# A change to a kernel

A Trainium2 kernel in raw Bass. Each change is traced through the code before it is run; then its result is given, and at the end why.

## The inputs

From the reference program:

~~~python
D_MODEL = 1024
BATCH = 1
SEQ = 512
DEPTH = 2
CHUNK = 64
N_META = 16
HEAD_DIM = 64
N_Q_HEADS = D_MODEL // HEAD_DIM
N_KV_HEADS = N_Q_HEADS // 4
GROUP = N_Q_HEADS // N_KV_HEADS
WINDOW = 128
WINDOW_CHUNKS = WINDOW // CHUNK
CONV_CH = D_MODEL
CONV_K = 31
D_FF = ((8 * D_MODEL // 3 + 127) // 128) * 128
Q_W = N_Q_HEADS * HEAD_DIM
KV_W = N_KV_HEADS * HEAD_DIM
P_IN = 2 * CONV_CH + Q_W + 2 * KV_W + 2 * D_MODEL
EPS = 1e-6
NEG = -1e30
kernel_name = "hybrid_conformer_swa_sink_meta"
_drawn_inputs = setup_inputs
def setup_inputs(seed: int = 0) -> dict:
    key = jax.random.key(seed)
    ks = jax.random.split(key, 24)
    nrm = lambda k, shape, s: jax.random.normal(k, shape, jnp.float32) * s
    gain = lambda k, shape: 1.0 + nrm(k, shape, 0.05)
    return {
        "x": nrm(ks[0], (BATCH, SEQ, D_MODEL), 1.0),
        "meta_tokens": nrm(ks[1], (N_META, D_MODEL), 1.0),
        "ffn1_norm": gain(ks[2], (DEPTH, D_MODEL)),
        "ffn1_w_in": nrm(ks[3], (DEPTH, D_MODEL, 2 * D_FF), D_MODEL ** -0.5),
        "ffn1_w_out": nrm(ks[4], (DEPTH, D_FF, D_MODEL), D_FF ** -0.5),
        "mix_norm": gain(ks[5], (DEPTH, D_MODEL)),
        "w_in": nrm(ks[6], (DEPTH, D_MODEL, P_IN), D_MODEL ** -0.5),
        "gate_bias": nrm(ks[7], (DEPTH, 2 * D_MODEL), 0.02),
        "conv_w": nrm(ks[8], (DEPTH, CONV_K, CONV_CH), CONV_K ** -0.5),
        "conv_b": nrm(ks[9], (DEPTH, CONV_CH), 0.02),
        "conv_ln_g": gain(ks[10], (DEPTH, CONV_CH)),
        "conv_ln_b": nrm(ks[11], (DEPTH, CONV_CH), 0.02),
        "conv_w_out": nrm(ks[12], (DEPTH, CONV_CH, D_MODEL), CONV_CH ** -0.5),
        "q_norm": gain(ks[13], (DEPTH, HEAD_DIM)),
        "k_norm": gain(ks[14], (DEPTH, HEAD_DIM)),
        "attn_sinks": nrm(ks[15], (DEPTH, N_Q_HEADS), 0.5),
        "attn_w_out": nrm(ks[16], (DEPTH, Q_W, D_MODEL), Q_W ** -0.5),
        "w_out": nrm(ks[17], (DEPTH, D_MODEL, D_MODEL), D_MODEL ** -0.5),
        "ffn2_norm": gain(ks[18], (DEPTH, D_MODEL)),
        "ffn2_w_in": nrm(ks[19], (DEPTH, D_MODEL, 2 * D_FF), D_MODEL ** -0.5),
        "ffn2_w_out": nrm(ks[20], (DEPTH, D_FF, D_MODEL), D_FF ** -0.5),
    }
def setup_inputs(seed=0):
    import zlib
    import numpy as np
    out = dict(_drawn_inputs(seed))
    spreads = {}
    factors = {'gate_bias': 8.0,
     'conv_b': 3.191,
     'conv_ln_b': 6.589,
     'q_norm': 8.0,
     'k_norm': 8.0,
     'attn_sinks': 8.0}
    for name, (base, spread) in spreads.items():
        noise = np.random.default_rng([zlib.crc32(name.encode()), seed]).standard_normal(out[name].shape)
        drawn = base * np.exp(spread * noise) if base else spread * noise
        out[name] = __import__('jax').numpy.asarray(drawn.astype(out[name].dtype))
    for name, factor in factors.items():
        out[name] = (out[name] * factor).astype(out[name].dtype)
    return out
~~~

## The kernel

This version passes the check below. Parts that the changes do not touch are left out, as marked.

~~~python
from contextlib import ExitStack
import concourse.bass as bass
from concourse import mybir
F32, F32R = mybir.dt.float32, mybir.dt.float32r
ACT = mybir.ActivationFunctionType
ALU = mybir.AluOpType
AX = mybir.AxisListType
P = 128
DEPTH, D, SEQ, META = 2, 1024, 512, 16
CHUNK, HD, CONV_K = 64, 64, 31
FF = 2816
NT = META + SEQ
# ... lines 13 to 19 stand in the diff
PAD = CHUNK - META
WIN = 2 * CHUNK
NEG = -1e30
EPS = 1e-6
O_B, O_Q = D, 2 * D
O_K = O_Q + NQ * HD
O_V = O_K + NKV * HD
O_GA = O_V + NKV * HD
O_GB = O_GA + D
R_FFN1, R_MIX, R_FFN2, R_CB, R_LG, R_LB, R_GA, R_GB, R_CW = range(9)
ROWS = R_CW + CONV_K
TB_GATE, TB_CONV = R_GA * DEPTH, R_CW * DEPTH
A, B, GA, GB = "a", "b", "ga", "gb"
FILL = [
    [(A, 0), (B, 0), (A, 1), (B, 1), (A, 2), (B, 2), (A, 3), (B, 3)],
    [(GA, 0), (GB, 0), (GA, 1), (GB, 1), (A, 4), (B, 4), (A, 5), (B, 5)],
# ... lines 36 to 54 stand in the diff
T_IN2 = T_MO + KD
T_OUT2 = T_IN2 + 2 * KF
NOUT = T_OUT2 + KD
NPOS = 1 + NCH
SB = 3
# ... lines 60 to 64 left out
def tap_order():
    order, active, left = [], [0], {j: 0 for j in range(KD)}
    nxt = 1
    while active:
# ... lines 69 to 73 left out
        if nxt < KD and (len(order) >= TAPS[5] + TAPS[6] if nxt == 1 else len(active) < 2):
            active.append(nxt)
            nxt += 1
    return order
ORDER = tap_order()
STEP_OF = {tap: n + 1 for n, tap in enumerate(ORDER)}
def tok0(pos):
# ... lines 81 to 88 stand in the diff
        def sb(name, shape, dt=F32, at=ctx):
            return at.enter_context(nc.sbuf_tensor(name, shape, dt))
        def sem(name):
# ... lines 92 to 99 stand in the diff
        prm = sb("prm", [P, KD, DEPTH * ROWS])
        lp = sb("lp", [P, KD, ROWS])
        gnext = sb("gnext", [P, KD])
        qk = sb("qk", [HD, 4])
        gkq = sb("gkq", [HD, DEPTH])
# ... lines 105 to 112 left out
        eps1, eps64, halves = sb("eps1", [P, 1]), sb("eps64", [P, 1]), sb("halves", [P, 2])
        ffn = ExitStack()
        hh, hl = sb("hh", [P, KF, NT], F32R, ffn), sb("hl", [P, KF, NT], F32R, ffn)
# ... lines 116 to 118 left out
        ah, al = sb("ah", [P, KD, NT], F32R, mix), sb("al", [P, KD, NT], F32R, mix)
# ... lines 120 to 122 left out
        kn = sb("kn", [P, PAD + NT], at=mix)
# ... lines 124 to 132 left out
        mh, ml = sb("mh", [P, KD, NT], F32R, mix), sb("ml", [P, KD, NT], F32R, mix)
# ... lines 134 to 140 left out
        pov = ctx.enter_context(nc.psum_tensor("pov", [P, 512], F32))
# ... lines 142 to 153 left out
        def first(post):
# ... lines 155 to 157 left out
        def slot(s, post=False):
            return bank(po[:, 2 * s:2 * s + 2, :], post)
        def cols(ap, post=False):
# ... lines 161 to 163 left out
        def pieces(post):
            return [(0, META, SEQ)] if post else [(h, h * NH, NH) for h in range(2)]
        def two(ap):
# ... lines 167 to 175 stand in the diff
        par_in = sem("par_in")
        const_done, halves_done = sem("const_done"), sem("halves_done")
        gkq_done = sem("gkq_done")
        x_hi, x_sq, x_lo = sem("x_hi"), sem("x_sq"), sem("x_lo")
        acc_done = sem("acc_done")
        stat_ready, std_ready, rms_ready = sem("stat_ready"), sem("std_ready"), sem("rms_ready")
        silu_done, sr_done = sem("silu_done"), sem("sr_done")
        h_hi, h_lo = sem("h_hi"), sem("h_lo")
        lay = sem("lay")
        qsq_ready, ksq_ready = sem("qsq_ready"), sem("ksq_ready")
        qk_stat = sem("qk_stat")
        qstd_ready, kstd_ready, v_ready = sem("qstd_ready"), sem("kstd_ready"), sem("v_ready")
        qrms_ready, krms_ready, kn_ready = sem("qrms_ready"), sem("krms_ready"), sem("kn_ready")
        kn_dup = sem("kn_dup")
        tanh_done, u_ready = sem("tanh_done"), sem("u_ready")
        s_ready, mask_done, m_ready = sem("s_ready"), sem("mask_done"), sem("m_ready")
        max_step, neg_step = sem("max_step"), sem("neg_step")
        exp_done, p_ready = sem("exp_done"), sem("p_ready")
        tr_ready, pt_ready, pv_done = sem("tr_ready"), sem("pt_ready"), sem("pv_done")
        o_hi, o_lo = sem("o_hi"), sem("o_lo")
        conv_step = sem("conv_step")
        den_step, lay0 = sem("den_step"), sem("lay0")
        ln_acc, ln_mu, ln_d, ln_sq, ln_var = (sem(f"ln_{n}") for n in ("acc", "mu", "d", "sq", "var"))
        ln_std, ln_r, ln_y, ln_silu, ln_hi, ln_lo = (
            sem(f"ln_{n}") for n in ("std", "r", "y", "silu", "hi", "lo"))
        mg_sum, mg_hi, mg_lo = (sem(f"mg_{n}") for n in ("sum", "hi", "lo"))
        fin_out = sem("fin_out")
# ... lines 203 to 213 stand in the diff
            return l * 3 + which
        def lead(l):
            return 1 if l == LAST else 0
        def place(l, g, pos):
            if l == LAST:
# ... lines 219 to 222 left out
        def short(l, g, i):
            return l == LAST and (i < 2 or i > 2 and FILL[g][i - 3][0] in (GA, GB))
        @block.sync
# ... lines 226 to 329 stand in the diff
                xm = resid[:, bass.ds(m, 1), t:].rearrange("p k n -> p (k n)")
                func(xh[:, bass.ds(m, 1), t:].rearrange("p k n -> p (k n)"), xm, ACT.Identity,
                     scale=gain).then_inc(x_hi, 1)
                func(sq_of(which)[:, s, t:], xm, ACT.Square).then_inc(x_sq, 1)
            def sq_of(which):
                return sq_m if which == 2 else sq_f[:, :, :]
            def gain_of(row, m):
                if row is None:
                    return gnext[:, bass.ds(m, 1)]
                return lp[:, bass.ds(m, 1), row:row + 1].rearrange("p a b -> p (a b)")
            def std(l, which):
                act.wait_ge(stat_ready, norm(l, which) + 1)
# ... lines 342 to 391 stand in the diff
                if i == (lead(l) if b == 0 else 0):
                    act.wait_ge(m_ready, (l * GROUPS + g) * NBAT + b + 1)
                for h in range(2):
                    scale, bias = qrms[:, b * SB + i, h:h + 1], negm[:, i, h:h + 1]
# ... lines 396 to 400 left out
            def take_pt(l, g, pos):
# ... lines 402 to 408 left out
                func(ptm[:, :], ptr[0:MB, 2 * P:3 * P], ACT.Copy).then_inc(pt_ready, 1)
# ... lines 410 to 412 left out
            def take_o(l, g, b):
                act.wait_ge(pv_done, place(l, g, (b + 1) * SB) + 1)
                dst, src = o_view(ah[:, 2 * g:2 * g + 2, :], l, b)
                func(dst, src, ACT.Copy).then_inc(o_hi, 1)
            def head_std(l, g):
                act.wait_ge(qk_stat, l * GROUPS + g + 1)
                func(qstd[:, lead(l):, :], qss[:, lead(l):, :], ACT.Sqrt, bias=eps64[:, :]).then_inc(qstd_ready, 1)
                func(two(t0[0:HD, :]), pstat[0:HD, :, 0:NH], ACT.Sqrt, bias=eps1[0:HD, :],
                     scale=1.0 / HD).then_inc(kstd_ready, 1)
                func(vw[:, :, :], ptr[:, :].rearrange("p (c d) -> p c d", d=HD), ACT.Copy)
                func(vm[0:META, 0:HD], pov[0:META, 64:64 + HD], ACT.Copy)
                func(vm[:, HD:P], pov[0:MB, 128:128 + HD], ACT.Copy).then_inc(v_ready, 1)
            def fill_tanh(l, g, i):
                kind, j = FILL[g][i - 3]
                if kind == A:
                    return
                act.wait_ge(out_taken, tile(l, T_MIX) + g * GB_N + i + 3)
                if kind == B:
                    func(t1[:, :], t1[:, :], ACT.Tanh, scale=0.5).then_inc(tanh_done, 1)
                else:
                    buf, row = (ga, R_GA) if kind == GA else (gb, R_GB)
                    a = first(l == LAST)
                    func(buf[:, j, a:], buf[:, j, a:], ACT.Tanh, scale=0.5,
                         bias=lp[:, j, row:row + 1])
            def square_q(l, g, j):
                act.wait_ge(out_taken, tile(l, T_MIX) + g * GB_N + j + 3)
# ... lines 439 to 454 stand in the diff
                        take_pt(l, g - 1, 7)
                    if g == 0:
                        std(l, 1)
# ... lines 458 to 466 left out
                    act.wait_ge(out_taken, tile(l, T_MIX) + g * GB_N + 2 + 3)
                    func(t0[0:HD, :], kvp[0:HD, PAD:], ACT.Square).then_inc(ksq_ready, 1)
# ... lines 469 to 500 left out
                    fill_tanh(l, g, 10)
                g = GROUPS - 1
                for pos in (6, 7, 8):
# ... lines 504 to 510 stand in the diff
                a = first(post)
                for k in range(KD):
                    act.wait_ge(ln_d, l * KD + k + 1)
# ... lines 514 to 522 left out
                for k in range(KD):
# ... lines 524 to 527 left out
                    func(xh[:, k, a:], cv[:, k, a:], ACT.Copy).then_inc(ln_hi, 1)
                    if k in (2, 6):
                        block_hi(B_ATT + (7 if k == 2 else 8))
                block_hi(B_ATT + 9)
                for m in range(KD):
# ... lines 533 to 554 stand in the diff
                    if mid and k == (kt - 2 if before else kt // 2):
                        mid()
                    for w, v, end in ((wh, mh_, False), (wh, ml_, False), (wl, mh_, True)):
                        for h, t, width in pieces(post):
                            ins = mm(po[:, 2 * out_slot + h, 0:width], w[:, s, k, :],
                                     v[:, k, t:t + width],
                                     start=begin and k == 0 and w is wh and v is mh_,
                                     stop=last and k == kt - 1 and end, skip_group_check=True)
                if done:
                    ins.then_inc(blk_used, 1)
            def free(l, t):
                pe.wait_ge(out_taken, tile(l, t) + 1)
            def stat(l, which):
                acc = acc_m if which == 2 else acc_f[:, :]
                pe.wait_ge(acc_done, (norm(l, which) + 1) * (KD + 2))
                for h, t, width in pieces(drops(l, which)):
                    ins = mm(pstat[:, h, 0:width], ones[:, :], acc[:, t:t + width], start=True, stop=True)
                ins.then_inc(stat_ready, 1)
            def x_tile(l, which):
# ... lines 574 to 606 stand in the diff
            mm(ptr[:, 0:1], ident[:, :], ones[:, 0:1], start=True, stop=True).then_inc(pv_done, 1)
            def head_stats(l, g):
                pe.wait_ge(ksq_ready, l * GROUPS + g + 1)
                pe.wait_ge(qsq_ready, 2 * (l * GROUPS + g) + 2)
                pe.wait_ge(o_lo, (l * GROUPS + g) * NBAT + 1)
# ... lines 612 to 622 left out
            def scores(l, g, b):
                n = (l * GROUPS + g) * NBAT + b
                if b == 0:
                    pe.wait_ge(kn_dup, 16 * (l * GROUPS + g + 1))
# ... lines 627 to 639 left out
            def turn(l, g, pos):
# ... lines 641 to 653 left out
            def mix_values(l, g, pos):
# ... lines 655 to 662 left out
                dst = pov[:, 0:384].rearrange("p (j n) -> p j n", j=2)[:, :, off:off + w]
# ... lines 664 to 670 left out
            def mixer_in(l):
                for g in range(GROUPS):
                    T = lambda pos, gg=g: turn(l, gg, pos)
                    V = lambda pos, gg=g: mix_values(l, gg, pos)
                    S = lambda b, gg=g: scores(l, gg, b)
                    before = g - 1
                    def do(*steps):
                        return lambda: [f() for f in steps]
                    mids = {7: do(lambda: S(1)), 8: do(lambda: V(0), lambda: T(1)),
# ... lines 680 to 683 left out
                    if g:
                        mids[0] = do(lambda: V(6, before), lambda: T(7, before))
                        ends[0] = do(lambda: V(7, before), lambda: T(8, before))
                        mids[1] = do(lambda: V(8, before))
                    else:
                        mids[0] = do(lambda: stat(l, 1))
# ... lines 690 to 696 stand in the diff
            def attn_out_start(l):
                g = GROUPS - 1
                V = lambda pos: mix_values(l, g, pos)
# ... lines 700 to 713 stand in the diff
                ffn_out(l, 0, B_OUT1, T_OUT1)
                mixer_in(l)
                attn_out_start(l)
                def ln_sum(count, done):
                    pe.wait_ge(ln_acc, l * LN_SUMS + count)
                    for h, t, width in pieces(post):
                        ins = mm(pstat[:, h, 0:width], ones[:, :], acc_m[:, t:t + width],
                                 start=True, stop=True)
                    ins.then_inc(done, 1)
# ... lines 723 to 737 stand in the diff
        @block.vector
        def _(dve):
            tt, ts, stt = nc.vector.tensor_tensor, nc.vector.tensor_scalar, nc.vector.scalar_tensor_tensor
            flat = lambda ap: ap.rearrange("p k n -> p (k n)")
# ... lines 742 to 748 left out
            nc.vector.memset(sdif[:, :, :], 0.0).then_inc(out_taken, 2)
            nc.vector.memset(smax[:, :, :], 0.0).then_inc(o_lo, 1)
            dve.wait_ge(par_in, 48)
            tt(gkq[:, :], qk[:, 0:DEPTH], qk[:, DEPTH:], ALU.mult).then_inc(gkq_done, 1)
# ... lines 753 to 789 left out
            def ffn_in(l, f, n_in, t_in, which):
                rms_of(l, which)
                post = drops(l, which)
                a = first(post)
                def step(t):
                    n = (l * 2 + f) * KF + t
                    dve.wait_ge(rms_ready, norm(l, which) + 1)
                    ready(l, n_in + 2 * t)
                    tt(cols(t0[:, :], post), slot(0, post), cols(rms[:, :], post), ALU.mult).then_inc(out_taken, 1)
                    dve.wait_ge(silu_done, n + 1)
                    tt(t0[:, a:], t0[:, a:], rms[:, a:], ALU.mult).then_inc(sr_done, 1)
                    ready(l, n_in + 2 * t + 1)
                    dve.wait_ge(sr_done, n + 1)
                    tt(cols(t1[:, :], post), slot(1, post), cols(t0[:, :], post), ALU.mult).then_inc(out_taken, 1)
                    dve.wait_ge(h_hi, n + 1)
                    tt(at(hl, t, a), t1[:, a:], at(hh, t, a).bitcast(F32), ALU.subtract).then_inc(h_lo, 1)
                step(0)
                if which == 0:
                    layer_params(l)
                with dve.Fori(1, KF) as t:
                    step(t)
            def resid_out(l, n_out, per, t_out, which, row):
                lw, ww = (l, which) if which < 3 else (l + 1, 0)
                acc = acc_m if ww == 2 else acc_f[:, :]
                post = l == LAST and which > 1
                if lw < DEPTH:
                    nc.vector.memset(acc, 0.0).then_inc(acc_done, 2)
                with dve.Fori(0, KD // 2) as i:
                    for s in range(2):
                        m = 2 * i + s
                        ready(l, n_out + per * m + per - 1)
                        stt(cols(at(resid, m), post), slot(s, post), 0.5, cols(at(resid, m), post), ALU.mult, ALU.add)\
                            .then_inc(out_taken, 1)
                        if lw == DEPTH:
                            continue
                        gain = gnext[:, bass.ds(m, 1)] if row is None else flat(
                            lp[:, bass.ds(m, 1), row:row + 1])
                        x_lo_part(lw, ww, m, s, gain)
            def taps(l, begin, last):
                a = first(l == LAST)
                for j, k in ORDER[begin:last]:
                    u = ub[:, j % U_SLOTS, k + a:k + NT]
                    w = lp[:, j, R_CW + k:R_CW + k + 1]
                    if k == 0:
                        dve.wait_ge(u_ready, l * KD + j + 1)
                        ts(cv[:, j, a:], u, w, lp[:, j, R_CB:R_CB + 1], ALU.mult, ALU.add).then_inc(conv_step, 1)
                    else:
                        dve.wait_ge(conv_step, l * KD * CONV_K + STEP_OF[j, k - 1])
                        stt(cv[:, j, a:], u, w, cv[:, j, a:], ALU.mult, ALU.add).then_inc(conv_step, 1)
            def take(l, g, i):
                n = g * GB_N + i
                ready(l, B_MIX + n)
                if i < 2:
                    dst = qb[:, :, i]
                elif i == 2:
                    dst = kvp[:, PAD:]
                else:
                    kind, j = FILL[g][i - 3]
# ... lines 848 to 853 left out
                    dst = t1[:, :] if kind == B else (ga if kind == GA else gb)[:, j, :]
# ... lines 855 to 876 left out
            def row_max(l, g, b):
# ... lines 878 to 892 left out
                tt(negm[:, :, :], negm[:, :, :], ns, ALU.min).then_inc(neg_step, 1)
                dve.wait_ge(neg_step, n + 1)
                tt(sdif[:, :, :], negm[:, :, :], ns, ALU.subtract).then_inc(m_ready, 1)
            def norm_p(l, g, b):
                n = (l * GROUPS + g) * NBAT + b
                dve.wait_ge(exp_done, n + 1)
                tt(rden[:, :, :], psum[:, :, :], sexp[:, :, :], ALU.add).then_inc(den_step, 1)
# ... lines 900 to 907 left out
            def o_lo_part(l, g, b):
                dve.wait_ge(o_hi, (l * GROUPS + g) * NBAT + b + 1)
                a, z = o_from(l, b), tok0(b * SB + SB - 1) + CHUNK
# ... lines 911 to 924 stand in the diff
                nc.vector.memset(vm[:, :], 0.0)
                rms_of(l, 1)
                dve.wait_ge(rms_ready, norm(l, 1) + 1)
                tap, inputs = 0, 0
                for g in range(GROUPS):
                    for i in range(GB_N):
# ... lines 931 to 943 left out
                            row_max(l, g, 2)
                        if i == 10:
                            o_lo_part(l, g, 1)
# ... lines 947 to 957 stand in the diff
                            row_max(l, g, 1)
                        if i == 9:
                            norm_p(l, g, 2)
                post = l == LAST
                a = first(post)
                def take_att(m):
                    ready(l, B_ATT + m)
                    stt(cols(gb[:, m, :], post), cols(gb[:, m, :], post), 1.0, slot(m % 2, post), ALU.add, ALU.mult)\
                        .then_inc(out_taken, 1)
                late = len(ORDER) - tap
# ... lines 968 to 1001 left out
                for k in range(KD + 1):
                    if k < KD:
                        tt(cv[:, k, a:], cv[:, k, a:], rms[:, a:], ALU.mult).then_inc(ln_y, 1)
# ... lines 1005 to 1012 left out
                for m in range(KD):
# ... lines 1014 to 1016 left out
                    stt(cols(t1[:, :], post), cols(ga[:, m, :], post), 1.0, slot(m % 2, post), ALU.add, ALU.mult)\
                        .then_inc(out_taken, 1)
                    dve.wait_ge(out_taken, tile(l, T_CONV) + m + 3)
                    tt(t1[:, a:], t1[:, a:], gb[:, m, a:], ALU.add).then_inc(mg_sum, 1)
                    dve.wait_ge(mg_hi, l * KD + m + 1)
# ... lines 1022 to 1042 stand in the diff
    import concourse.bacc as bacc
    from concourse.bass_utils import run_bass_kernel_spmd
    nc = bacc.Bacc("TRN2", target_bir_lowering=False, num_devices=1)
    arrays, args = {}, []
    for name, a in laid_out(inputs).items():
        arrays[f"in_{name}"] = a
        args.append(nc.dram_tensor(f"in_{name}", a.shape, mybir.dt.from_np(a.dtype), kind="ExternalInput").ap())
# ... lines 1050 to 1053 left out
~~~

## The check

Each version is built for the chip and then run in the instruction-level simulator with its race detector on. The run must end, and the outputs must be finite and agree with the reference within bounds. A version can fail by a data race, a semaphore race, a deadlock, NaN or inf, wrong values, a read of memory that it has not written, or a refusal by the build. The simulator fills memory that was never written with NaN and refuses most reads of bytes that still belong to an earlier tile. The race detector takes semaphore waits and drains, with what follows from them, as order. Queue order serves between TensorE's matmuls and transposes, except in the row-tile case below; on another engine it does not order a compute instruction's write after an earlier compute instruction's read, whatever the distance. It also counts as data races, when nothing orders them, two engines on one PSUM bank and 32-partition quadrant, reads included; two matmuls from different row tiles of one tiling mode into one bank and quadrant; and two Pool instructions in which different Q7 cores both read or both write the same 16 partitions, the cores being counted from each operand's start partition. A wait on an engine's compute instruction covers its earlier compute instructions. Most reads of SBUF or PSUM bytes last written under another tensor's name are refused, padding included.

## Change 1, to the kernel above

~~~diff
--- before.py
+++ after.py
@@ -13,7 +13,8 @@
 NH = NT // 2
 LAST = DEPTH - 1
 KD, KF = D // P, FF // P
-KB = KF // 2
+OUT_K = ((0, KD), (KD, 2 * KD), (2 * KD, KF))
+SLOTS = 4
 NQ, NKV = D // HD, D // HD // 4
 GROUPS = NKV
 NCH = SEQ // CHUNK
@@ -36,19 +37,18 @@
     [(GA, 2), (GB, 2), (GA, 3), (GB, 3), (A, 6), (B, 6), (A, 7), (B, 7)],
     [(GA, 4), (GB, 4), (GA, 5), (GB, 5), (GA, 6), (GB, 6), (GA, 7), (GB, 7)],
 ]
-CONSTS = 4
+CONSTS = 5
 GB_N = 11
-LO_MIX = GROUPS * GB_N - 2
 TAPS = (9, 8, 7, 6, 7, 8, 3, 7, 4, 5, 8)
 LATE = 9
 U_SLOTS = 4
 LN_SUMS = 2 * KD - 1
-B_IN1, B_OUT1, B_MIX = 0, 2 * KF, 2 * KF + 2 * KD
+B_IN1, B_OUT1, B_MIX = 0, 2 * KF, 2 * KF + 3 * KD
 B_ATT = B_MIX + GROUPS * GB_N
 B_CONV, B_MO = B_ATT + KD, B_ATT + 2 * KD
 B_IN2 = B_MO + KD
 B_OUT2 = B_IN2 + 2 * KF
-NBLK = B_OUT2 + 2 * KD
+NBLK = B_OUT2 + 3 * KD
 T_IN1, T_OUT1, T_MIX = 0, 2 * KF, 2 * KF + KD
 T_ATT = T_MIX + GROUPS * GB_N
 T_CONV, T_MO = T_ATT + KD, T_ATT + 2 * KD
@@ -81,8 +81,33 @@
     return 0 if pos == 0 else META + CHUNK * (pos - 1)
 def npos(pos):
     return META if pos == 0 else CHUNK
-def build(nc, x, params, qk_gain, sinks, ffn1_w_in, ffn1_w_out, w_in, conv_w_out, attn_w_out, w_out,
-          ffn2_w_in, ffn2_w_out, out):
+def block_k(n):
+    for first in (B_OUT1, B_OUT2):
+        if first <= n < first + 3 * KD:
+            a, b = OUT_K[(n - first) % 3]
+            return b - a
+    return KD
+def block_source(n):
+    square = ((B_ATT, "attn_w_out"), (B_CONV, "conv_w_out"), (B_MO, "w_out"))
+    for first, name in ((B_IN1, "ffn1_w_in"), (B_IN2, "ffn2_w_in")):
+        if first <= n < first + 2 * KF:
+            t, up = divmod(n - first, 2)
+            return name, 0, ((t * P + up * FF, P),)
+    for first, name in ((B_OUT1, "ffn1_w_out"), (B_OUT2, "ffn2_w_out")):
+        if first <= n < first + 3 * KD:
+            m, piece = divmod(n - first, 3)
+            return name, OUT_K[piece][0], ((m * P, P),)
+    for first, name in square:
+        if first <= n < first + KD:
+            return name, 0, (((n - first) * P, P),)
+    g, i = divmod(n - B_MIX, GB_N)
+    if i < 2:
+        return "w_in", 0, ((O_Q + (2 * g + i) * P, P),)
+    if i == 2:
+        return "w_in", 0, ((O_K + HD * g, HD), (O_V + HD * g, HD))
+    kind, j = FILL[g][i - 3]
+    return "w_in", 0, (({A: 0, B: O_B, GA: O_GA, GB: O_GB}[kind] + j * P, P),)
+def build(nc, x, params, qk_gain, sinks, weights, weights6, out):
     rows = lambda w: w.rearrange("l (k p) n -> p l k n", p=P)
     ctx = ExitStack()
     with ctx:
@@ -92,8 +117,7 @@
             return ctx.enter_context(nc.semaphore(name))
         resid = sb("resid", [P, KD, NT])
         xh, xl = sb("xh", [P, KD, NT], F32R), sb("xl", [P, KD, NT], F32R)
-        raw = sb("raw", [P, 2, KB, P])
-        wh, wl = sb("wh", [P, 2, KB, P], F32R), sb("wl", [P, 2, KB, P], F32R)
+        wh, wl = sb("wh", [P, SLOTS, KD, P], F32R), sb("wl", [P, SLOTS, KD, P], F32R)
         rms = sb("rms", [P, NT])
         t0, t1 = sb("t0", [P, NT]), sb("t1", [P, NT])
         ident, ones = sb("ident", [P, P]), sb("ones", [P, P])
@@ -167,9 +191,9 @@
             return ap.rearrange("p (h n) -> p h n", h=2)
         def two1(ap):
             return ap.rearrange("p k (h n) -> p (k h) n", h=2)
-        raw_in = [sem("raw_in0"), sem("raw_in1")]
-        hi_done = sem("hi_done")
-        lo_done, lo_mix = sem("lo_done"), sem("lo_mix")
+        w_hi = [sem(f"w_hi{s}") for s in range(SLOTS)]
+        w_neg = sem("w_neg")
+        w_lo = [sem(f"w_lo{s}") for s in range(SLOTS)]
         blk_used = sem("blk_used")
         out_taken = sem("out_taken")
         x_in = [sem(f"x_in{k}") for k in range(KD)]
@@ -203,11 +227,8 @@
         block = ctx.enter_context(nc.Block())
         def blk(l, n):
             return l * NBLK + n
-        def wait_lo(eng, l, n, late):
-            if isinstance(n, int) and B_MIX + 2 <= n < B_ATT:
-                eng.wait_ge(lo_mix, l * LO_MIX + n - B_MIX - 1)
-            else:
-                eng.wait_ge(lo_done, blk(l, n) + 3 - LO_MIX * (l + late))
+        def turn_of(l, n, i=0):
+            return n % SLOTS, (l * NBLK + n) // SLOTS + i + 1
         def tile(l, n):
             return l * NOUT + n
         def norm(l, which):
@@ -226,104 +247,57 @@
         def _(sp):
             def load_x(k):
                 sp.dma_start(resid[:, k, :], x[:, k, :]).then_inc(x_in[k], 16)
-            def load_block(l, n, s, halves, late):
-                wait_lo(sp, l, n - 2, late)
-                for dst, src in halves:
-                    sp.dma_start(dst, src).then_inc(raw_in[s], 16)
-            def square(l, n, s, w, col, layer=None, late=False):
-                src = rows(w)
-                layer = l if layer is None else layer
-                load_block(l, n, s, [
-                    (raw[:, s, k:k + 4, :],
-                     src[:, bass.ds(layer, 1), k:k + 4, bass.ds(col, P)].rearrange("p l k n -> p (l k) n"))
-                    for k in (4, 0)], late)
-            def ffn_pair(l, layer, n_in, w_i, t, late=False):
-                square(l, n_in + 2 * t, 0, w_i, t * P, layer, late)
-                square(l, n_in + 2 * t + 1, 1, w_i, t * P + FF, layer, late)
-            def ffn_loads(l, n_in, n_out, w_i, w_o, start, late=False):
-                with sp.Fori(start, KF) as t:
-                    ffn_pair(l, l, n_in, w_i, t, late)
-                src = rows(w_o)
-                with sp.Fori(0, KD) as m:
-                    for s in range(2):
-                        load_block(l, n_out + 2 * m + s, s, [
-                            (raw[:, s, a:b, :],
-                             src[:, bass.ds(l, 1), s * KB + a:s * KB + b, bass.ds(m * P, P)]
-                             .rearrange("p l k n -> p (l k) n"))
-                            for a, b in ((0, 6), (6, KB))], late)
-            load_x(0)
-            load_x(1)
-            square(0, B_IN1, 0, ffn1_w_in, 0)
-            for k in range(2, KD):
+            for k in range(KD):
                 load_x(k)
-            square(0, B_IN1 + 1, 1, ffn1_w_in, FF)
             for l in range(DEPTH):
-                ffn_loads(l, B_IN1, B_OUT1, ffn1_w_in, ffn1_w_out, 1)
-                src = rows(w_in)
                 for g in range(GROUPS):
-                    for i in range(GB_N):
-                        n = B_MIX + g * GB_N + i
-                        if i == 2:
-                            load_block(l, n, n % 2, [
-                                (raw[:, n % 2, 0:KD, a:a + HD],
-                                 src[:, bass.ds(l, 1), :, c + HD * g:c + HD * g + HD]
-                                 .rearrange("p l k n -> p (l k) n"))
-                                for a, c in ((0, O_K), (HD, O_V))], False)
-                        else:
-                            if i < 2:
-                                col = O_Q + (2 * g + i) * P
-                            else:
-                                kind, j = FILL[g][i - 3]
-                                col = {A: 0, B: O_B, GA: O_GA, GB: O_GB}[kind] + j * P
-                            square(l, n, n % 2, w_in, col)
-                        if i == 7:
-                            sp.wait_ge(kn_ready, l * GROUPS + g + 1)
-                            sp.dma_start(kn[HD:P, PAD:], kn[0:HD, PAD:]).then_inc(kn_dup, 16)
-                for n0, w in ((B_ATT, attn_w_out), (B_CONV, conv_w_out), (B_MO, w_out)):
-                    if n0 == B_ATT:
-                        for s in range(2):
-                            square(l, n0 + s, s, w, s * P)
-                    with sp.Fori(n0 == B_ATT, KD // 2) as i:
-                        for s in range(2):
-                            square(l, n0 + 2 * i + s, s, w, i * 2 * P + s * P, late=True)
-                ffn_loads(l, B_IN2, B_OUT2, ffn2_w_in, ffn2_w_out, 0, True)
-                if l < LAST:
-                    ffn_pair(l + 1, l + 1, B_IN1, ffn1_w_in, 0)
+                    sp.wait_ge(kn_ready, l * GROUPS + g + 1)
+                    sp.dma_start(kn[HD:P, PAD:], kn[0:HD, PAD:]).then_inc(kn_dup, 16)
             for m in range(KD):
                 sp.wait_ge(out_taken, tile(LAST, T_OUT2) + m + 3)
                 sp.dma_start(out[:, m, :], resid[:, m, META:]).then_inc(fin_out, 16)
             sp.wait_ge(fin_out, 16 * KD)
         @block.gpsimd
         def _(pool):
-            nc.gpsimd.memset(eps64[:, :], HD * EPS).then_inc(lo_done, 2)
+            nc.gpsimd.memset(eps64[:, :], HD * EPS).then_inc(const_done, 1)
             nc.gpsimd.memset(ident[:, :], 0.0).then_inc(const_done, 1)
             nc.gpsimd.memset(ones[:, :], 1.0).then_inc(const_done, 1)
             nc.gpsimd.memset(eps1[:, :], EPS).then_inc(const_done, 1)
-            pool.wait_ge(const_done, 3)
+            pool.wait_ge(const_done, 4)
             nc.gpsimd.affine_select(out=ident[:, :], in_=ident[:, :], compare_op=ALU.not_equal, fill=1.0,
                                     base=0, pattern=[[-1, P]], channel_multiplier=1).then_inc(const_done, 1)
-            def lo(l, n, s, k):
-                pool.wait_ge(hi_done, blk(l, n) + 1)
-                nc.gpsimd.tensor_tensor(wl[:, s, 0:k, :], raw[:, s, 0:k, :],
-                                        wh[:, s, 0:k, :].bitcast(F32), ALU.subtract).then_inc(lo_done, 1)
+            source, counts = [], [0, 0]
             for l in range(DEPTH):
-                for n0, count, k in ((B_IN1, 2 * KF, KD), (B_OUT1, 2 * KD, KB),
-                                     (B_MIX, 2, KD), (B_ATT, B_IN2 - B_ATT, KD),
-                                     (B_IN2, 2 * KF, KD), (B_OUT2, 2 * KD, KB)):
-                    with pool.Fori(0, count // 2) as i:
-                        for s in range(2):
-                            lo(l, n0 + 2 * i + s, s, k)
+                for n in range(NBLK):
+                    six = block_k(n) != KD
+                    source.append((weights6 if six else weights)[counts[six], :, :, :])
+                    counts[six] += 1
+            total = DEPTH * NBLK
+            for n in range(total + 1):
+                if n < total:
+                    k = block_k(n % NBLK)
+                    if n >= SLOTS:
+                        pool.wait_ge(blk_used, n - SLOTS + 3)
+                    pool.dma_start(wh[:, n % SLOTS, 0:k, :], source[n]).then_inc(w_hi[n % SLOTS], 16)
+                if n:
+                    m = n - 1
+                    k = block_k(m % NBLK)
+                    pool.wait_ge(w_neg, m + 1)
+                    pool.dma_start(wl[:, m % SLOTS, 0:k, :], source[m], accum_op=ALU.add)\
+                        .then_inc(w_lo[m % SLOTS], 16)
         @block.scalar
         def _(act):
             func = nc.scalar.activation
             act.dma_start(prm[:, :, :], params).then_inc(par_in, 16)
             act.dma_start(qk[:, :], qk_gain).then_inc(par_in, 16)
             act.dma_start(sink[:, :, :, :], sinks).then_inc(par_in, 16)
-            def hi(l, half, s, k):
-                pair = l * (NBLK // 2) + half
-                act.wait_ge(raw_in[s], pair * 32 + 32)
-                act.wait_ge(blk_used, pair * 2 + s + 1)
-                func(wh[:, s, 0:k, :], raw[:, s, 0:k, :], ACT.Copy).then_inc(hi_done, 1)
+            def neg(l, n, i=0):
+                if isinstance(i, int) and l * NBLK + n >= DEPTH * NBLK:
+                    return
+                k = block_k(n % NBLK)
+                s, turn = turn_of(l, n, i)
+                act.wait_ge(w_hi[s], turn * 16)
+                func(wl[:, s, 0:k, :], wh[:, s, 0:k, :].bitcast(F32), ACT.Copy, scale=-1.0).then_inc(w_neg, 1)
             def x_parts(l, which, m, s, gain):
                 act.wait_ge(acc_done, norm(l, which) * (KD + 2) + m + 1)
                 t = first(drops(l, which))
@@ -342,50 +316,49 @@
                 post = drops(l, which)
                 func(cols(t0[:, :], post), bank(pstat, post), ACT.Sqrt, bias=eps1[:, :], scale=1.0 / D)\
                     .then_inc(std_ready, 1)
-            def ffn_in(l, half, f, n_in, t_in, which, nxt):
+            def ffn_in(l, f, n_in, t_in, which):
                 a = first(drops(l, which))
-                def step(t, begins, last):
-                    def hi_s(s):
-                        hi(l, nxt[0] // 2 if last else half + t + 1, s, nxt[1] if last else KD)
-                    if begins:
-                        std(l, which)
-                    hi_s(0)
-                    act.wait_ge(out_taken, tile(l, t_in) + 2 * t + 3)
+                def pair(i):
+                    for j in range(2):
+                        neg(l, n_in + 3 + 2 * j, i)
+                        act.wait_ge(out_taken, tile(l, t_in) + 4 * i + 2 * j + 3)
+                        func(t0[:, a:], t0[:, a:], ACT.Silu).then_inc(silu_done, 1)
+                        neg(l, n_in + 4 + 2 * j, i)
+                        act.wait_ge(out_taken, tile(l, t_in) + 4 * i + 2 * j + 4)
+                        func(hh[:, bass.ds(2 * i + j, 1), a:].rearrange("p k n -> p (k n)"), t1[:, a:], ACT.Copy)\
+                            .then_inc(h_hi, 1)
+                std(l, which)
+                last = KF // 2 - 1
+                with act.Fori(0, last) as i:
+                    pair(i)
+                n_in, i = n_in + 4 * last, 0
+                t_in += 4 * last
+                for j in range(2):
+                    neg(l, n_in + 3 + 2 * j)
+                    act.wait_ge(out_taken, tile(l, t_in) + 2 * j + 3)
                     func(t0[:, a:], t0[:, a:], ACT.Silu).then_inc(silu_done, 1)
-                    hi_s(1)
-                    act.wait_ge(out_taken, tile(l, t_in) + 2 * t + 4)
-                    func(hh[:, bass.ds(t, 1), a:].rearrange("p k n -> p (k n)"), t1[:, a:], ACT.Copy)\
-                        .then_inc(h_hi, 1)
-                step(0, True, False)
-                with act.Fori(1, KF - 1) as t:
-                    step(t, False, False)
-                step(KF - 1, False, True)
-            def resid_out(l, half, t_out, which, row, nxt):
+                    neg(l, n_in + 4 + 2 * j)
+                    act.wait_ge(out_taken, tile(l, t_in) + 2 * j + 4)
+                    func(hh[:, 2 * last + j, a:], t1[:, a:], ACT.Copy).then_inc(h_hi, 1)
+            def x_out(l, m, t_out, which, row):
                 lw, ww = (l, which) if which < 3 else (l + 1, 0)
-                def step(i, last):
-                    for j in range(2):
-                        m = 2 * i + j
-                        for s in range(2):
-                            if last and j:
-                                if nxt:
-                                    hi(l, nxt[0] // 2, s, nxt[1])
-                            else:
-                                hi(l, half + m + 1, s, KB)
-                        x_out(m, j)
-                def x_out(m, j):
-                    if lw == DEPTH:
-                        return
-                    act.wait_ge(out_taken, tile(l, t_out) + m + 3)
-                    x_parts(lw, ww, m, j, gain_of(row, m))
-                return step, x_out
+                if lw == DEPTH:
+                    return
+                act.wait_ge(out_taken, tile(l, t_out) + m + 3)
+                x_parts(lw, ww, m, m % 2, gain_of(row, m))
+            def ffn_out(l, n_out, t_out, which, row):
+                for m in range(KD):
+                    for p in range(3):
+                        neg(l, n_out + 3 * m + p + 3)
+                    x_out(l, m, t_out, which, row)
             act.wait_ge(const_done, CONSTS)
             func(negm[:, 0, 0:1], eps1[:, :], ACT.Copy).then_inc(pt_ready, 1)
             act.wait_ge(par_in, 48)
             for m in range(KD):
                 act.wait_ge(x_in[m], 16)
                 x_parts(0, 0, m, m % 2, prm[:, m, R_FFN1 * DEPTH:R_FFN1 * DEPTH + 1])
-                if m in (1, 5):
-                    hi(0, 0, m // 4, KD)
+                if m in (0, 3, 5):
+                    neg(0, m // 2)
             def attn_exp(l, g, b, i):
                 if b == 0 and i < lead(l):
                     return
@@ -439,16 +412,12 @@
                 a = first(l == LAST)
                 func(qsq[:, a:, j], qb[:, a:, j], ACT.Square).then_inc(qsq_ready, 1)
             for l in range(DEPTH):
-                ffn_in(l, B_IN1 // 2, 0, B_IN1, T_IN1, 0, (B_OUT1, KB))
+                ffn_in(l, 0, B_IN1, T_IN1, 0)
                 act.wait_ge(lay, l + 1)
-                step, _ = resid_out(l, B_OUT1 // 2, T_OUT1, 1, R_MIX, (B_MIX, KD))
-                with act.Fori(0, KD // 2 - 1) as i:
-                    step(i, False)
-                step(KD // 2 - 1, True)
+                ffn_out(l, B_OUT1, T_OUT1, 1, R_MIX)
                 for g in range(GROUPS):
                     def h(i):
-                        n = B_MIX + g * GB_N + i + 2
-                        hi(l, n // 2, n % 2, KD)
+                        neg(l, B_MIX + g * GB_N + i + 3)
                     spill = g > 0
                     if spill:
                         take_pt(l, g - 1, 6)
@@ -504,7 +473,7 @@
                     take_pt(l, g, pos)
                 take_o(l, g, 2)
                 def block_hi(n):
-                    hi(l, n // 2, n % 2, KD)
+                    neg(l, n + 1)
                 block_hi(B_ATT + 2)
                 block_hi(B_ATT + 3)
                 post = l == LAST
@@ -533,22 +502,18 @@
                     block_hi(B_CONV + 2 + m)
                     act.wait_ge(mg_sum, l * KD + m + 1)
                     func(mh[:, m, a:], t1[:, a:], ACT.Copy).then_inc(mg_hi, 1)
-                _, x_out = resid_out(l, 0, T_MO, 2, R_FFN2, None)
-                with act.Fori(0, KD // 2) as i:
-                    for s in range(2):
-                        hi(l, (B_MO + 2) // 2 + i, s, KD)
-                        x_out(2 * i + s, s)
-                ffn_in(l, B_IN2 // 2, 1, B_IN2, T_IN2, 2, (B_OUT2, KB))
-                step, _ = resid_out(l, B_OUT2 // 2, T_OUT2, 3, None, (NBLK, KD) if l < LAST else None)
-                with act.Fori(0, KD // 2 - 1) as i:
-                    step(i, False)
-                step(KD // 2 - 1, True)
+                for m in range(KD):
+                    neg(l, B_MO + 3 + m)
+                    x_out(l, m, T_MO, 2, R_FFN2)
+                ffn_in(l, 1, B_IN2, T_IN2, 2)
+                ffn_out(l, B_OUT2, T_OUT2, 3, None)
         @block.tensor
         def _(pe):
             mm, tr = nc.tensor.matmul, nc.tensor.transpose
-            def products(l, n, s, out_slot, kt, mh_, ml_, begin=True, last=True, before=None, mid=None,
-                         k0=0, done=True, post=False, late=False):
-                wait_lo(pe, l, n, late)
+            def products(l, n, out_slot, kt, mh_, ml_, begin=True, last=True, before=None, mid=None,
+                         k0=0, done=True, post=False, i=0):
+                s, turn = turn_of(l, n, i)
+                pe.wait_ge(w_lo[s], turn * 16)
                 for k in range(k0, kt):
                     if before:
                         before(k)
@@ -574,33 +539,29 @@
                 return lambda k: pe.wait_ge(x_lo, norm(l, which) * KD + k + 1)
             def ffn_in(l, n_in, t_in, which):
                 post = drops(l, which)
-                def step(t, begins):
-                    free(l, t_in + 2 * t)
-                    outer = norm(l, which) == 0
-                    products(l, n_in + 2 * t, 0, 0, KD, xh, xl, before=x_tile(l, which) if begins else None,
-                             mid=(lambda: stat(l, which)) if begins and not outer else None, post=post,
-                             late=which == 2)
-                    if begins and outer:
-                        stat(l, which)
-                    free(l, t_in + 2 * t + 1)
-                    products(l, n_in + 2 * t + 1, 1, 1, KD, xh, xl, post=post, late=which == 2)
-                step(0, True)
-                with pe.Fori(1, KF) as t:
-                    step(t, False)
+                def pair(i, begins):
+                    for j in range(2):
+                        first_one = begins and j == 0
+                        outer = norm(l, which) == 0
+                        free(l, t_in + 4 * i + 2 * j)
+                        products(l, n_in + 2 * j, 0, KD, xh, xl, before=x_tile(l, which) if first_one else None,
+                                 mid=(lambda: stat(l, which)) if first_one and not outer else None, post=post, i=i)
+                        if first_one and outer:
+                            stat(l, which)
+                        free(l, t_in + 4 * i + 2 * j + 1)
+                        products(l, n_in + 2 * j + 1, 1, KD, xh, xl, post=post, i=i)
+                pair(0, True)
+                with pe.Fori(1, KF // 2) as i:
+                    pair(i, False)
             def ffn_out(l, f, n_out, t_out):
                 post = drops(l, 2 * f)
-                def step(i, begins):
-                    for j in range(2):
-                        free(l, t_out + 2 * i + j)
-                        for s in range(2):
-                            if begins and j == 0:
-                                pe.wait_ge(h_lo, (l * 2 + f) * KF + KB * (s + 1))
-                            products(l, n_out + 4 * i + 2 * j + s, s, j, KB,
-                                     hh[:, s * KB:(s + 1) * KB, :], hl[:, s * KB:(s + 1) * KB, :],
-                                     begin=s == 0, last=s == 1, post=post, late=f == 1)
-                step(0, True)
-                with pe.Fori(1, KD // 2) as i:
-                    step(i, False)
+                for m in range(KD):
+                    free(l, t_out + m)
+                    for p, (a, b) in enumerate(OUT_K):
+                        if m == 0:
+                            pe.wait_ge(h_lo, (l * 2 + f) * KF + b)
+                        products(l, n_out + 3 * m + p, m % 2, b - a, hh[:, a:b, :], hl[:, a:b, :],
+                                 begin=p == 0, last=p == 2, post=post)
             pe.wait_ge(const_done, CONSTS)
             pe.wait_ge(halves_done, 4)
             tr(ptr[:, 0:P], ident[:, :], ident[:, :]).then_inc(blk_used, 2)
@@ -690,7 +651,7 @@
                     for i in range(GB_N):
                         n = g * GB_N + i
                         free(l, T_MIX + n)
-                        products(l, B_MIX + n, n % 2, n % 2, KD, xh, xl, mid=mids.get(i),
+                        products(l, B_MIX + n, n % 2, KD, xh, xl, mid=mids.get(i),
                                  before=x_tile(l, 1) if n == 0 else None, post=short(l, g, i))
                         if i in ends:
                             ends[i]()
@@ -700,14 +661,14 @@
                 T = lambda pos: turn(l, g, pos)
                 for m in range(2):
                     free(l, T_ATT + m)
-                    products(l, B_ATT + m, m, m, KD - 2, ah, al, last=False, done=False, late=True, post=l == LAST,
+                    products(l, B_ATT + m, m, KD - 2, ah, al, last=False, done=False, post=l == LAST,
                              mid=(lambda: (V(6), T(7))) if m == 0 else (lambda: V(8)))
                     if m == 0:
                         V(7)
                         T(8)
                 pe.wait_ge(o_lo, (l + 1) * GROUPS * NBAT + 1)
                 for m in range(2):
-                    products(l, B_ATT + m, m, m, KD, ah, al, begin=False, k0=KD - 2, late=True, post=l == LAST)
+                    products(l, B_ATT + m, m, KD, ah, al, begin=False, k0=KD - 2, post=l == LAST)
             for l in range(DEPTH):
                 post = l == LAST
                 ffn_in(l, B_IN1, T_IN1, 0)
@@ -723,15 +684,15 @@
                 ln_sum(KD - 1, ln_mu)
                 for m in range(2, KD):
                     free(l, T_ATT + m)
-                    products(l, B_ATT + m, m % 2, m % 2, KD, ah, al, late=True, post=post,
+                    products(l, B_ATT + m, m % 2, KD, ah, al, post=post,
                              mid=(lambda: ln_sum(LN_SUMS, ln_var)) if m == 4 else None)
                 for m in range(KD):
                     free(l, T_CONV + m)
-                    products(l, B_CONV + m, m % 2, m % 2, KD, xh, xl, late=True, post=post,
+                    products(l, B_CONV + m, m % 2, KD, xh, xl, post=post,
                              before=(lambda k: pe.wait_ge(ln_lo, l * KD + k + 1)) if m == 0 else None)
                 for m in range(KD):
                     free(l, T_MO + m)
-                    products(l, B_MO + m, m % 2, m % 2, KD, mh, ml, late=True, post=post,
+                    products(l, B_MO + m, m % 2, KD, mh, ml, post=post,
                              before=(lambda k: pe.wait_ge(mg_lo, l * KD + k + 1)) if m == 0 else None)
                 ffn_in(l, B_IN2, T_IN2, 2)
                 ffn_out(l, 1, B_OUT2, T_OUT2)
@@ -911,14 +872,9 @@
                 src = pov[:, 0:384].rearrange("p (j n) -> p j n", j=2)[:, :, 0:z - a]
                 js = slice(2 * g, 2 * g + 2)
                 tt(al[:, js, a:z], src, ah[:, js, a:z].bitcast(F32), ALU.subtract).then_inc(o_lo, 1)
-            def lo(l, n):
-                s = n % 2
-                dve.wait_ge(hi_done, blk(l, n) + 1)
-                tt(flat(wl[:, s, 0:KD, :]), flat(raw[:, s, 0:KD, :]), flat(wh[:, s, 0:KD, :]).bitcast(F32),
-                   ALU.subtract).then_inc(lo_mix, 1)
             for l in range(DEPTH):
                 ffn_in(l, 0, B_IN1, T_IN1, 0)
-                resid_out(l, B_OUT1, 2, T_OUT1, 1, R_MIX)
+                resid_out(l, B_OUT1, 3, T_OUT1, 1, R_MIX)
                 nc.vector.memset(ub[:, :, 0:CONV_K - 1], 0.0)
                 nc.vector.memset(kvp[:, 0:PAD], 0.0)
                 nc.vector.memset(kn[:, 0:PAD], 0.0)
@@ -947,11 +903,7 @@
                         n = tap
                         while n < min(tap + TAPS[i], len(ORDER)) and ORDER[n][0] < inputs:
                             n += 1
-                        before = min(tap + 3, n)
-                        taps(l, tap, before)
-                        if g * GB_N + i + 2 < GROUPS * GB_N:
-                            lo(l, B_MIX + g * GB_N + i + 2)
-                        taps(l, before, n)
+                        taps(l, tap, n)
                         tap = n
                         inputs += glu(l, g, i)
                         if i == 6:
@@ -1022,21 +974,28 @@
                     tt(ml[:, m, a:], t1[:, a:], mh[:, m, a:].bitcast(F32), ALU.subtract).then_inc(mg_lo, 1)
                 resid_out(l, B_MO, 1, T_MO, 2, R_FFN2)
                 ffn_in(l, 1, B_IN2, T_IN2, 2)
-                resid_out(l, B_OUT2, 2, T_OUT2, 3, None)
-_INS = ["ffn1_w_in", "ffn1_w_out", "w_in", "conv_w_out", "attn_w_out", "w_out", "ffn2_w_in", "ffn2_w_out"]
+                resid_out(l, B_OUT2, 3, T_OUT2, 3, None)
 def laid_out(inputs):
     import numpy as np
     f = {name: np.asarray(a) for name, a in inputs.items()}
     tiles = lambda a: np.ascontiguousarray(a.T.reshape(KD, P, a.shape[0]).transpose(1, 0, 2))
     rows = [f[n] for n in ("ffn1_norm", "mix_norm", "ffn2_norm", "conv_b", "conv_ln_g", "conv_ln_b")]
     rows += [f["gate_bias"].reshape(2 * DEPTH, D), f["conv_w"].reshape(DEPTH * CONV_K, D)]
+    whole, short = [], []
+    for l in range(DEPTH):
+        for n in range(NBLK):
+            name, k0, columns = block_source(n)
+            k = block_k(n)
+            w = np.concatenate([f[name][l, k0 * P:(k0 + k) * P, c:c + n_] for c, n_ in columns], axis=1)
+            (whole if k == KD else short).append(w.reshape(k, P, P).transpose(1, 0, 2))
     heads = f["attn_sinks"].reshape(DEPTH, GROUPS, 2, 2).transpose(2, 0, 1, 3)
     return {
         "x": tiles(np.concatenate([f["meta_tokens"], f["x"][0]])),
         "params": tiles(np.concatenate(rows)),
         "qk_gain": np.ascontiguousarray(np.concatenate([f["q_norm"], f["k_norm"]]).T),
         "sinks": np.ascontiguousarray(np.tile(heads, (HD, 1, 1, 1))),
-        **{name: np.ascontiguousarray(f[name]) for name in _INS},
+        "weights": np.stack(whole),
+        "weights6": np.stack(short),
     }
 def kernel(**inputs):
     import numpy as np
~~~

### Trace

1. Hunks in order.
 - Constants: `KB` becomes `OUT_K` (8, 8, 6 k-tiles) and `SLOTS = 4`. `CONSTS` goes to 5, `LO_MIX` goes, the out projections take 3 blocks per tile.
 - `block_k`, `block_source` and the `build` signature: weights come pre-tiled as `weights` and `weights6`.
 - `raw` goes; `wh`, `wl` become `[P, 4, 8, P]` F32R.
 - Semaphores: `raw_in`, `hi_done`, `lo_done`, `lo_mix` go; `w_hi[4]`, `w_neg`, `w_lo[4]` come. `turn_of` replaces `wait_lo`.
 - SP: only x, the `kn` copy and the output. Pool: all weight DMAs, the second accumulating. ACT: `neg` replaces `hi`.
 - ACT and PE loops rewritten in pairs or unrolled; DVE loses `lo`; `resid_out` takes `per` 3; `laid_out` builds the blocks.

2. Numbers. KF=22, KD=8: B_OUT1=44, B_MIX=44+24=68, B_ATT=68+44=112, B_CONV=120, B_MO=128, B_IN2=136, B_OUT2=180, NBLK=204. `turn_of` uses `n % SLOTS`, Pool uses the global `n % SLOTS`. Do they differ in layer 1? 204 = 4·51, so they agree, for `n` beyond NBLK too. The turn is `(l*204+n)//4 + i + 1`; loops step 4 blocks per `i`, so the slot stays and the turn rises by one.

3. Space. Before: three buffers of 2·11·128·4 = 11264 B, 33792 in all. After: two of 4·8·128·4 = 16384 B, 32768. It shrinks.

4. Block contents. `w.reshape(k,P,P).transpose(1,0,2)` gives [p,k,col], as the old `rows` view did. Gate/up use `t*P + up*FF`; the third mixer block joins 64 K and 64 V columns. Each layer gives 188 whole and 16 short blocks, and Pool's `counts[six]` walks the same order. `OUT_K[2]` is (16,22): k=6, the DMA fills `0:6`, `neg` writes `0:6`, and `products` gets kt=`b-a`=6. No unwritten k-tile is read. The dict order of `laid_out` matches the new `build` signature; the call itself is not printed.

5. Count of `neg`. Prologue, m in (0,3,5): blocks 0,1,2. `ffn_in`: ten trips of four, 3..42, then the tail 43..46. `block_k` of 44, 45, 46 is 8, 8, 6, and the tail uses Python ints, so it is resolved correctly. `ffn_out`: 47..70, which is B_MIX+2. The mixer starts at `h(0)` = B_MIX+3; `h(10)` of g=3 is B_ATT+2. `block_hi(B_ATT+2)` gives `neg(B_ATT+3)`, on to `B_CONV+3+7` = B_MO+2; then B_MO+3..B_MO+10 = B_IN2+2. B_IN2+3 follows, and the last `ffn_out` ends at NBLK+2, blocks 0..2 of layer 1. In the last layer the guard returns. Some `h` and `block_hi` calls are unprinted, but both wrappers shift all of them by exactly one. Total 408, in order, as Pool's `wait_ge(w_neg, m + 1)` needs.

6. Slot reuse. Load n waits `blk_used >= n-1`. PE's opening transpose gives 2 and block j makes it j+3, so n-1 means block n-4 is used. n=4 waits for 3, block 0; n=407 waits for 406, block 403. So PE's reads of `wh` and `wl` end before the reload. ACT's read of `wh` for n-4 is covered by Pool's earlier wait on `w_neg`. ACT's next write of `wl` follows `w_hi`, which follows that same `blk_used`. PE waits on `w_lo` only; `w_hi` → ACT → `w_neg` → Pool → `w_lo` covers `wh` as well.

7. Can two DMAs fill one semaphore out of turn? The Trainium skill's DMA page says two in flight on one semaphore can satisfy a wait early. Load n+4 is issued only after block n was used, hence after both of n's DMAs landed. Each slot has one `w_hi` and one `w_lo` DMA in flight at most. The accumulate into `wl` runs beside no other access of those bytes: ACT's write is awaited, PE's read comes after.

8. Deadlock. Pool's order is load n, accumulate n-1. PE at block c needs accumulate c, which sits behind load c+1, which needs block c-3 used and accumulate c-1 issued. ACT at the position of block c runs `neg(c+3)`: load c+3 needs block c-1 used. The old `hi(c+2)` there needed block c used, which is stricter. Each `neg` comes one block earlier than the old `hi` and waits for less. In `ffn_out`, `neg(n_out+3m+5)` before `x_out(m)` needs block 3m+1 used; that needs tile m-2 taken, and ACT has served m-2 and m-1 already. The attention output: `h(10)` needs block B_ATT-2 only, `neg(B_ATT+3)` needs B_ATT-1, and `neg(B_ATT+4)` needs B_ATT, whose `o_lo` follows the `take_o` already issued. `std` before the first `neg` in `ffn_in` waits on PE's first block, whose `neg` is past. No cycle.

9. Constants. eps64, ident, ones and eps1 each give 1; Pool waits for 4, then the affine select makes 5 = `CONSTS`. ACT and PE wait for `CONSTS`, so eps64 is covered.

10. Removed waits. DVE's `wait_ge(hi_done, ...)` ordered it behind ACT. What leaned on it? The gate tanh on `ga` and `gb` has no semaphore. `take_att` reads `gb` after `ready(B_ATT+m)`; PE finished that block only after the last `o_lo`, DVE issued that after `o_hi` of `take_o(2)`, and ACT runs that after `fill_tanh(l, g, 10)`. Closed, and `ga` is read later still. `t1` for kind B is covered by `tanh_done`. PE at mixer block n now learns of DVE through `free` as far as the take of n-2; it loses up to three taps, which touch no PE data, and the attention steps that stood between that take and the old `lo`. Reuse of score and `p` buffers rests on unprinted lines.

11. SP's `kn` copy lost its place behind the block loads. The write to `kn[HD:P]` must follow PE's scores of the previous group. `kn_ready` follows DVE's take of block i=2, whose `ready` follows PE's earlier score matmuls, a wait covering earlier ones. Scores wait `kn_dup` 16 per group. Closed.

12. Operands. The first DMA goes F32 → F32R, a cast; the DMA page allows casts and accumulation only from GpSimd, which issues both. If it rounds, `wh` is the high part, `neg` writes -wh exactly, and the accumulate yields w - wh, rounded as before. Does accumulating with a cast build, and is the source added unrounded? The Trainium skill does not say that they exclude each other, nor the rounding order. If the source were rounded first, `wl` would be zero and precision would drop. This stays open. Each partition's run is 4096 B or 3072 B, 1024 elements at most, under the 2048 the page gives for the adder. ACT `Copy` with `scale=-1.0` SBUF to SBUF is ordinary.

13. PE and DVE indices. `ready(l, n_out + 3m + 2)` is the last piece. The out slot `m % 2` matches DVE's `s`. `begin=p == 0, last=p == 2` gives one accumulation group, and `h_lo` waits for 8, 16, 22. `hh[:, a:b]` matches the weight rows. ACT's `2*i + j` and `2*last + j` cover 0..21.

14. Weighing. Counts, slots, turns and orders close on printed lines. The riskiest access is the accumulating DMA into `wl`; its order is closed by `pool.wait_ge(w_neg, m + 1)` and `pe.wait_ge(w_lo[s], turn * 16)`. Its cast-with-add arithmetic is the remaining doubt, then the unprinted attention waits. The forecast is a pass.

Verdict before the run: it passes the check (chance of passing: 75 in 100).

### Result

The version passed the check. It also gave the right result on a Trainium2 chip.

## Why change 1 passed

A near version read memory that it had not written, or went out of bounds:

~~~text
RuntimeError: Attempt to read data for sbuf tensor wl (id: 10) accessed memory that's uninitialized
~~~

From that version to this one:

~~~diff
--- before.py
+++ after.py
@@ -359,5 +359,5 @@
                 x_parts(0, 0, m, m % 2, prm[:, m, R_FFN1 * DEPTH:R_FFN1 * DEPTH + 1])
                 if m in (0, 3, 5):
-                    neg(0, (m + 1) // 2)
+                    neg(0, m // 2)
             def attn_exp(l, g, b, i):
                 if b == 0 and i < lead(l):
~~~

The single counter `w_neg` carries no block number. Pool adds block m's weights after `pool.wait_ge(w_neg, m + 1)`, so ACT must run `neg` once per block, in block order. The opening is the easiest place to break this: the lookahead there is written by hand.

With `if m in (0, 3, 5): neg(0, m // 2)` the blocks are 0, 1, 2. `ffn_in` then starts at `neg(l, n_in + 3, 0)`, block 3, and the sequence has no gap.

The near version's `(m + 1) // 2` gives 0, 2, 3. Block 1 is never negated. Pool issues the load of block 2 before it waits for `w_neg` 2, so ACT's `neg` of block 2 can run and raises the counter to 2. Pool then issues block 1's `accum_op=ALU.add` into `wl[:, 1, 0:8, :]`, which nothing has written. An accumulating DMA reads its destination, so the simulator refuses with "sbuf tensor wl ... uninitialized". The message names the tensor only; slot 1 as the slot is likely, by this count.

That an accumulate reads its destination comes from the DMA page of the Trainium skill and agrees with the message. The one-for-one counting comes from the code. The passing version also ran right on the chip.

The trace in hindsight. Step 5 decided it: it evaluated the prologue as blocks 0, 1, 2, ran the sequence on to 408 and tied it to `pool.wait_ge(w_neg, m + 1)`. Step 7 adds that ACT's write of `wl` precedes the accumulate. 

The doubt in step 12, a float32 source added into an F32R destination by DMA, is settled for this kernel: it built, and its values passed in the simulator and were right on the chip. The exact rounding order is not shown.

Step 11 rests on left-out lines (the `kn_ready` increment and the place of the last scores of a group). Steps 5 and 10 lean in part on unprinted `h`, `block_hi` and attention lines.

To carry over. Where hand-written lookahead feeds one counter shared by all blocks, evaluate the prologue's index expression for each trip and check that it joins the loop's first index without a gap. A block skipped in the prologue can still let the count be met, and an accumulating DMA then reads a destination that nothing wrote.
